# A change to a kernel

A Trainium2 kernel in Tile. Each change is traced through the code before it is run; then its result is given, and at the end why.

## The reference

~~~python
import math
import jax, jax.numpy as jnp
from jax import lax
import numpy as np
D_MODEL = 1024
BATCH = 1
SEQ = 1024
DEPTH = 2
N_META = 16
CHUNK = 64
N_PAD = (-N_META) % CHUNK
DN_HEADS = 4
DN_HEAD_DIM = 128
DN_WIDTH = DN_HEADS * DN_HEAD_DIM
SC_GROUPS = 4
SC_WIDTH = D_MODEL - DN_WIDTH
MIX_WIDTH = DN_WIDTH + SC_WIDTH
DN_CONV = 3
SC_CONV = 3
D_FF = ((-(-8 * D_MODEL // 3) + 255) // 256) * 256
RMS_EPS = 1e-6
L2_EPS = 1e-6
IN_SIZES = (3 * DN_WIDTH, DN_WIDTH, 2 * DN_HEADS, 2 * DN_HEADS, SC_WIDTH, SC_WIDTH, SC_WIDTH)
IN_WIDTH = 4 * DN_WIDTH + 4 * DN_HEADS + 3 * SC_WIDTH
kernel_name = "hymba_gdn_shortconv_encoder"
def rmsnorm(x, w):
    xf = x.astype(jnp.float32)
    y = xf * lax.rsqrt(jnp.mean(xf * xf, axis=-1, keepdims=True) + RMS_EPS)
    return (y * w.astype(jnp.float32)).astype(x.dtype)
def l2norm(x):
    xf = x.astype(jnp.float32)
    return xf * lax.rsqrt(jnp.sum(xf * xf, axis=-1, keepdims=True) + L2_EPS)
def depthwise_conv_centred(x, w):
    K, C = w.shape
    return lax.conv_general_dilated(
        x, w.astype(x.dtype)[:, None, :], window_strides=(1,),
        padding=[(K // 2, K // 2)], dimension_numbers=('NWC', 'WIO', 'NWC'),
        feature_group_count=C)
def chunk_gated_delta_rule(q, k, v, g, beta):
    Bsz, T, H, Dk = q.shape
    Dv = v.shape[-1]
    N = T // CHUNK
    def to_chunks(t):
        return jnp.swapaxes(t.reshape((Bsz, N, CHUNK) + t.shape[2:]), 2, 3)
    q = to_chunks(q) * (Dk ** -0.5)
    k = to_chunks(k)
    v = to_chunks(v)
    g = to_chunks(g)
    beta = to_chunks(beta)
    G = jnp.cumsum(g, axis=-1)
    incl = jnp.tril(jnp.ones((CHUNK, CHUNK), dtype=bool))
    strict = jnp.tril(jnp.ones((CHUNK, CHUNK), dtype=bool), -1)
    decay_mat = jnp.exp(jnp.where(incl, G[..., :, None] - G[..., None, :], -jnp.inf))
    kb = k * beta[..., None]
    vb = v * beta[..., None]
    M = jnp.where(strict, jnp.einsum('bnhid,bnhjd->bnhij', kb, k) * decay_mat, 0.0)
    A = M + jnp.eye(CHUNK, dtype=M.dtype)
    u = lax.linalg.triangular_solve(A, vb, left_side=True, lower=True, unit_diagonal=True)
    w = lax.linalg.triangular_solve(A, kb * jnp.exp(G)[..., None], left_side=True, lower=True,
                                    unit_diagonal=True)
    attn = jnp.einsum('bnhid,bnhjd->bnhij', q, k) * decay_mat
    q_dec = q * jnp.exp(G)[..., None]
    k_dec = k * jnp.exp(G[..., -1:] - G)[..., None]
    g_last = jnp.exp(G[..., -1])
    def step(S, inp):
        u_c, w_c, qd_c, kd_c, a_c, gl_c = inp
        v_new = u_c - jnp.einsum('bhcd,bhde->bhce', w_c, S)
        o = jnp.einsum('bhcd,bhde->bhce', qd_c, S) + jnp.einsum('bhij,bhje->bhie', a_c, v_new)
        S = S * gl_c[..., None, None] + jnp.einsum('bhcd,bhce->bhde', kd_c, v_new)
        return S, o
    S0 = jnp.zeros((Bsz, H, Dk, Dv), jnp.float32)
    xs = tuple(jnp.moveaxis(t, 1, 0) for t in (u, w, q_dec, k_dec, attn, g_last))
    _, o = lax.scan(step, S0, xs)
    o = jnp.transpose(o, (1, 0, 3, 2, 4))
    return o.reshape(Bsz, T, H, Dv)
def hybrid_mixer(h, w_in, conv_qkv_w, a_log, dt_bias, dn_norm_w, sc_conv_w, w_out):
    Bsz, L, _ = h.shape
    proj = h @ w_in.astype(h.dtype)
    idx = list(np.cumsum(IN_SIZES)[:-1])
    qkv, z, b_raw, a_raw, sc_b, sc_c, sc_h = jnp.split(proj, idx, axis=-1)
    qkv = jax.nn.silu(depthwise_conv_centred(qkv, conv_qkv_w))
    q, k, v = jnp.split(qkv, 3, axis=-1)
    q = l2norm(q.reshape(Bsz, L, DN_HEADS, DN_HEAD_DIM))
    k = l2norm(k.reshape(Bsz, L, DN_HEADS, DN_HEAD_DIM))
    v = v.reshape(Bsz, L, DN_HEADS, DN_HEAD_DIM).astype(jnp.float32)
    beta = jax.nn.sigmoid(b_raw.astype(jnp.float32)).reshape(Bsz, L, 2, DN_HEADS)
    g = -jnp.exp(a_log.astype(jnp.float32)) * jax.nn.softplus(
        a_raw.astype(jnp.float32).reshape(Bsz, L, 2, DN_HEADS) + dt_bias.astype(jnp.float32))
    def lpad(t):
        return jnp.pad(t, ((0, 0), (N_PAD, 0)) + ((0, 0),) * (t.ndim - 2))
    def flip(t):
        return jnp.flip(t, axis=1)
    qp, kp, vp, gp, bp = lpad(q), lpad(k), lpad(v), lpad(g), lpad(beta)
    o_fwd = chunk_gated_delta_rule(qp, kp, vp, gp[:, :, 0], bp[:, :, 0])
    o_bwd = flip(chunk_gated_delta_rule(flip(qp), flip(kp), flip(vp),
                                        flip(gp[:, :, 1]), flip(bp[:, :, 1])))
    o = (o_fwd + o_bwd)[:, N_PAD:]
    o = o * lax.rsqrt(jnp.mean(o * o, axis=-1, keepdims=True) + RMS_EPS)
    zf = z.astype(jnp.float32).reshape(Bsz, L, DN_HEADS, DN_HEAD_DIM)
    o = (o * dn_norm_w.astype(jnp.float32) * jax.nn.silu(zf)).reshape(Bsz, L, DN_WIDTH)
    o = o.astype(h.dtype)
    y_sc = sc_b * depthwise_conv_centred(sc_c * sc_h, sc_conv_w)
    mix = jnp.concatenate([o, y_sc], axis=-1)
    return mix @ w_out.astype(h.dtype)
def swiglu(h, w_gate_up, w_down):
    gate, up = jnp.split(h @ w_gate_up.astype(h.dtype), 2, axis=-1)
    return (jax.nn.silu(gate) * up) @ w_down.astype(h.dtype)
def setup_inputs(seed: int = 0) -> dict:
    key = jax.random.key(seed)
    ks = jax.random.split(key, 16)
    f32 = jnp.float32
    x = jax.random.normal(ks[0], (BATCH, SEQ, D_MODEL), f32)
    meta_tokens = jax.random.normal(ks[1], (N_META, D_MODEL), f32)
    norm1_w = 1.0 + 0.01 * jax.random.normal(ks[2], (DEPTH, D_MODEL), f32)
    w_in = jax.random.normal(ks[3], (DEPTH, D_MODEL, IN_WIDTH), f32) * D_MODEL ** -0.5
    conv_qkv_w = jax.random.normal(ks[4], (DEPTH, DN_CONV, 3 * DN_WIDTH), f32) * DN_CONV ** -0.5
    a_log = jnp.log(jax.random.uniform(ks[5], (DEPTH, 2, DN_HEADS), f32, minval=1.0, maxval=16.0))
    dt = jnp.exp(jax.random.uniform(ks[6], (DEPTH, 2, DN_HEADS), f32,
                                    minval=math.log(1e-3), maxval=math.log(1e-1)))
    dt_bias = dt + jnp.log(-jnp.expm1(-dt))
    dn_norm_w = 1.0 + 0.01 * jax.random.normal(ks[7], (DEPTH, DN_HEAD_DIM), f32)
    sc_conv_w = jax.random.normal(ks[8], (DEPTH, SC_CONV, SC_WIDTH), f32) * SC_CONV ** -0.5
    w_out = jax.random.normal(ks[9], (DEPTH, MIX_WIDTH, D_MODEL), f32) * MIX_WIDTH ** -0.5
    norm2_w = 1.0 + 0.01 * jax.random.normal(ks[10], (DEPTH, D_MODEL), f32)
    w_gate_up = jax.random.normal(ks[11], (DEPTH, D_MODEL, 2 * D_FF), f32) * D_MODEL ** -0.5
    w_down = jax.random.normal(ks[12], (DEPTH, D_FF, D_MODEL), f32) * D_FF ** -0.5
    final_norm_w = 1.0 + 0.01 * jax.random.normal(ks[13], (D_MODEL,), f32)
    return {"x": x, "meta_tokens": meta_tokens, "norm1_w": norm1_w, "w_in": w_in,
            "conv_qkv_w": conv_qkv_w, "a_log": a_log, "dt_bias": dt_bias,
            "dn_norm_w": dn_norm_w, "sc_conv_w": sc_conv_w, "w_out": w_out,
            "norm2_w": norm2_w, "w_gate_up": w_gate_up, "w_down": w_down,
            "final_norm_w": final_norm_w}
def reference(x, meta_tokens, norm1_w, w_in, conv_qkv_w, a_log, dt_bias, dn_norm_w,
              sc_conv_w, w_out, norm2_w, w_gate_up, w_down, final_norm_w):
    Bsz = x.shape[0]
    meta = jnp.broadcast_to(meta_tokens.astype(x.dtype)[None], (Bsz, N_META, D_MODEL))
    h = jnp.concatenate([meta, x], axis=1)
    for l in range(DEPTH):
        h = h + hybrid_mixer(rmsnorm(h, norm1_w[l]), w_in[l], conv_qkv_w[l], a_log[l],
                             dt_bias[l], dn_norm_w[l], sc_conv_w[l], w_out[l])
        h = h + swiglu(rmsnorm(h, norm2_w[l]), w_gate_up[l], w_down[l])
    h = rmsnorm(h, final_norm_w)
    return h[:, N_META:]
_drawn_inputs = setup_inputs
def setup_inputs(seed=0):
    import zlib
    import numpy as np
    out = dict(_drawn_inputs(seed))
    spreads = {}
    factors = {'meta_tokens': 2.865,
     'norm1_w': 3.116,
     'dn_norm_w': 8.0,
     'norm2_w': 6.153,
     'final_norm_w': 5.486}
    for name, (base, spread) in spreads.items():
        noise = np.random.default_rng([zlib.crc32(name.encode()), seed]).standard_normal(out[name].shape)
        drawn = base * np.exp(spread * noise) if base else spread * noise
        out[name] = __import__('jax').numpy.asarray(drawn.astype(out[name].dtype))
    for name, factor in factors.items():
        out[name] = (out[name] * factor).astype(out[name].dtype)
    return out
~~~

## The kernel

This version passes the check below. Parts that the changes do not touch are left out, as marked.

~~~python
from contextlib import ExitStack
import concourse.bass as bass
import concourse.tile as tile
from concourse import mybir
from concourse._compat import with_exitstack
F32 = mybir.dt.float32
F32R = mybir.dt.float32r
BF16 = mybir.dt.bfloat16
AF = mybir.ActivationFunctionType
ALU = mybir.AluOpType
DEPTH = 2
D = 1024
KT = 8
NMETA = 16
L = 1040
H = 4
HD = 128
FT = 22
# ... lines 19 to 26 left out
FULL = [(0, 348), (348, 694), (694, 1040)]
TAIL = [(16, 528), (528, 1040)]
LATE = [(14, 356), (356, 698), (698, 1040)]
NP = FT // 2
BLOCKS = (3, 3, 3, 2)
@with_exitstack
def trunk(ctx: ExitStack, tc: tile.TileContext, xT, w_in, w_ba, w_out, w_gu, w_dn,
          par_d, alog_d, dtb_d, cst_d, eye_d, out):
    nc = tc.nc
    sb = ctx.enter_context(tc.tile_pool(name="sb", bufs=1))
    wp = ctx.enter_context(tc.tile_pool(name="wp", bufs=3))
    dram = ctx.enter_context(tc.tile_pool(name="dram", bufs=1, space=bass.MemoryType.DRAM))
    psp = ctx.enter_context(tc.tile_pool(name="psp", bufs=2, space=bass.MemoryType.PSUM))
    cnt = [0]
    def nm(p):
        cnt[0] += 1
        return f"{p}_{cnt[0]}"
    def big(tag, dt=F32):
        return sb.tile([128, 4, L], dt, tag=tag, name=nm(tag))
    def row(tag, dt=F32, bufs=1):
        return sb.tile([128, L], dt, tag=tag, bufs=bufs, name=nm(tag))
    def t2k(tag):
        return sb.tile([128, 4, 128], F32, tag="ck2", bufs=5, name=nm(tag))
    def c4k(tag="c"):
        return sb.tile([128, L], F32, tag="c", bufs=2, name=nm(tag))
    def bank(tag):
        return psp.tile([128, 512], F32, tag=tag, bufs={"acc": 3, "a": 1, "f": 2, "b": 2}[tag], name=nm("p" + tag))
    def pa():
        return bank("a")
    turn = [0]
    def pacc():
        return bank("acc")
    def pwide():
        turn[0] += 1
        return bank(("acc", "f", "acc", "f", "acc")[turn[0] % 5])
    def pfirst():
        turn[0] += 1
        return bank(("f", "f", "acc")[turn[0] % 3])
    dep = mybir.DependencyInfo(mybir.DependencyClass.Sync, mybir.DependencyReason.DATA)
    def after(ins, prev):
        if prev is not None:
            tc.add_manual_dep(ins.ins, prev.ins.name, dep, reason="order")
        return ins
    def at_prio(p):
        tc.cur_priority = p
    mm = nc.tensor.matmul
    act = nc.scalar.activation
    tt = nc.vector.tensor_tensor
    stt = nc.vector.scalar_tensor_tensor
    ts = nc.vector.tensor_scalar
    ptt = nc.gpsimd.tensor_tensor
    dma = nc.sync.dma_start
    adma = nc.scalar.dma_start
    qdma = nc.gpsimd.dma_start
    par = sb.tile([128, P_W], F32, name="par")
    dma(par, par_d)
    ones = sb.tile([128, 128], F32, name="ones")
    nc.vector.memset(ones, 1.0)
    epsc = sb.tile([128, 1], F32, name="epsc")
    act(out=epsc, in_=ones[:, 0:1], func=AF.Copy, scale=EPS)
    spin = bank("a")
# ... lines 88 to 94 stand in the diff
        if raw is None:
            raw = wp.tile([128, WK, 128], F32, tag="raw", bufs=2, name=nm("raw"))
        dma(raw[:, 0:kk, :], src)
        lastw[0] = act(out=hi, in_=raw[:, 0:kk, :], func=AF.Copy)
        lastw[1] = tt(out=lo, in0=raw[:, 0:kk, :], in1=hi.bitcast(F32), op=ALU.subtract)
    def wload(src, nk):
        res = []
        step = min(nk, WK)
        for k0 in range(0, nk, step):
            kk = min(step, nk - k0)
            hi = wp.tile([128, WK, 128], F32R, tag="whi", name=nm("whi"))
            lo = wp.tile([128, WK, 128], F32R, tag="wlo", name=nm("wlo"))
            wsplit(src[:, k0:k0 + kk, :], hi[:, 0:kk, :], lo[:, 0:kk, :])
            for k in range(kk):
                res.append((hi[:, k, :], lo[:, k, :]))
        return res
    def dense_by_halves(ws, xs, chunks, evac, tags):
        banks = [bank(t) for t in tags]
        K = len(xs)
        for a in range(0, K, K // 2):
            for ps, (n0, n1) in zip(banks, chunks):
                for k in range(a, a + K // 2):
                    (wh, wl), (xh, xl) = ws[k], xs[k]
                    mm(ps[:, :n1 - n0], wh, xh[:, n0:n1], start=(k == 0), stop=False)
                    mm(ps[:, :n1 - n0], wh, xl[:, n0:n1], start=False, stop=False)
# ... lines 120 to 126 stand in the diff
    def dense(ws, xs, chunks, evac, pool=None):
        for (n0, n1) in chunks:
            n = n1 - n0
            ps = (pool or pacc)()
            K = len(xs)
            here = tc.cur_priority
            if mmp[0] is not None:
                at_prio(mmp[0])
            for k in range(K):
                (wh, wl), (xh, xl) = ws[k], xs[k]
                mm(ps[:, :n], wh, xh[:, n0:n1], start=(k == 0), stop=False)
                mm(ps[:, :n], wh, xl[:, n0:n1], start=False, stop=False)
                mm(ps[:, :n], wl, xh[:, n0:n1], start=False, stop=(k == K - 1))
            if mmp[0] is not None:
                mmp[0] = tc.cur_priority
                at_prio(here)
            here = tc.cur_priority
            if evp[0] is not None:
                at_prio(evp[0])
            evac(ps[:, :n], n0, n1)
# ... lines 147 to 153 stand in the diff
    def split_scaled(h, wcol, xh, xl):
        act(out=xh, in_=h, func=AF.Copy, scale=wcol)
        return stt(out=xl, in0=h, scalar=wcol, in1=xh.bitcast(F32), op0=ALU.mult, op1=ALU.subtract)
    def add_sq(h, ss, first, add=nc.vector.tensor_tensor, dve=False, prev=None):
        if first:
            after(act(out=ss, in_=h, func=AF.Square), prev)
        else:
            sq = c4k("sq")[:, 0:h.shape[1]]
            if dve:
                after(tt(out=sq, in0=h, in1=h, op=ALU.mult), prev)
            else:
                after(act(out=sq, in_=h, func=AF.Square), prev)
            add(out=ss, in0=ss, in1=sq, op=ALU.add)
    cols = {}
    spread = [None]
    def final_scale(parts):
        nt = sum(t.shape[1] for t in parts[0]) // 128
        ps = bank("a")
        for j in range(nt):
            for i, ts_ in enumerate(parts):
                t = ts_[j // 2][:, 128 * (j % 2):128 * (j % 2) + 128]
                mm(ps[:, j:j + 1], t, ones[:, 0:1], start=(i == 0), stop=(i == len(parts) - 1))
        r = sb.tile([128, 4], F32, tag="st", bufs=2, name=nm("rt"))[:, 0:nt]
        act(out=r, in_=ps[:, 0:nt], func=AF.Sqrt, scale=1.0 / D, bias=cols["eps"])
        nc.vector.reciprocal(out=r, in_=r)
        dg = t2k("dg")[:, 0:nt, :]
        spread[0] = tt(out=dg, in0=ident.unsqueeze(1).to_broadcast([128, nt, 128]), in1=r.unsqueeze(2).to_broadcast([128, nt, 128]), op=ALU.mult)
        bc = bank("b")
        for j in range(nt):
            mm(bc[:, 128 * j:128 * j + 128], ones, dg[:, j, :], start=True, stop=True)
        return bc[:, 0:128 * nt]
    def finish_bc(ss, n0, n1, dst, ps=None):
        e = (n1 - n0) // 4
        sums = ps is None
        ps = bank("a") if sums else ps
        for j in range(4 if sums else 0):
            mm(ps[32 * j:32 * j + 32, 0:e], ones[:, 0:32], ss[:, n0 + e * j:n0 + e * j + e], start=True, stop=True, skip_group_check=True)
        r = c4k("r")[:, 0:e]
        act(out=r, in_=ps[:, 0:e], func=AF.Sqrt, scale=1.0 / D, bias=cols["eps"])
        nc.vector.reciprocal(out=r, in_=r)
        dma(dst[:, 0:e], r.rearrange("(a b) c -> a b c", b=32)[:, 0, :])
        if 4 * e == L:
            dma(ss[:, n0:n1], dst.rearrange("a e -> (a e)").partition_broadcast(128))
        else:
            dma(ss[:, n0:n1].rearrange("p (a e) -> p a e", a=4), dst[:, 0:e].partition_broadcast(128))
    S = [(("a0", "a1", "a2"), "a3"), (("b0", "b1", "b2"), "b3")]
    def new_x(tags):
        (t0, t1, t2), r = tags
        A, B, C = big(t0, F32R), big(t1, F32R), big(t2, F32R)
        R = [row(r, F32R, 3) for _ in range(3)] + [row(r + "f", F32R)]
        return [(A[:, k, :], B[:, k, :]) for k in range(4)] + [(C[:, k, :], R[k]) for k in range(4)]
    x = new_x(S[0])
    h0 = [big(S[1][0][0]), big(S[1][0][1])]
    ss = row("rstd")
    hv = [h0[m // 4][:, m % 4, :] for m in range(KT)]
    lasts = []
    pre = {}
    for m in range(KT):
        cs = FULL if m == 0 else [(0, L)]
        for (n0, n1) in cs:
            dma(hv[m][:, n0:n1], xT[m][:, n0:n1])
# ... lines 215 to 231 left out
    jobs.extend([None, lambda: first_sums(0), lambda: first_sums(4)])
# ... lines 233 to 252 left out
    for l in range(DEPTH):
# ... lines 254 to 275 left out
        def conv(src, dst, wc, prev=None, a=0):
            b = a + 2 if a else 0
            after(act(out=dst[:, b:L], in_=src[:, b:L], func=AF.Copy, scale=pcol(wc + 1)), prev)
# ... lines 279 to 320 left out
                tt(out=sv[0][:, 36 * d:36 * d + 36].rearrange("p (c h) -> p c h", c=9), in0=psv[:, :, 1, 4 * d:4 * d + 4],
                   in1=dtb[:, l, 4 * d:4 * d + 4].unsqueeze(1).to_broadcast([128, 9, 4]), op=ALU.add)
                ts(out=sv[0][:, 72 + 36 * d:108 + 36 * d].rearrange("p (c h) -> p c h", c=9), in0=psv[:, :, 0, 4 * d:4 * d + 4], scalar1=-1.0, scalar2=None, op0=ALU.mult)
            act(out=sv[1], in_=sv[0], func=AF.Abs)
            act(out=sv[1], in_=sv[1], func=AF.Exp, scale=-1.0)
            ts(out=sv[2], in0=sv[1], scalar1=2.0, scalar2=None, op0=ALU.add)
            nc.vector.reciprocal(out=sv[2], in_=sv[2])
            tt(out=sv[1], in0=sv[1], in1=sv[2], op=ALU.mult)
            tt(out=sv[2], in0=sv[1], in1=sv[1], op=ALU.mult)
            ts(out=sv[3], in0=sv[2], scalar1=1.0 / 17.0, scalar2=None, op0=ALU.mult)
            for q in (15, 13, 11, 9, 7, 5, 3):
                stt(out=sv[3], in0=sv[3], scalar=1.0 / q, in1=sv[2], op0=ALU.add, op1=ALU.mult)
            stt(out=sv[3], in0=sv[3], scalar=1.0, in1=sv[1], op0=ALU.add, op1=ALU.mult)
            ts(out=sv[0], in0=sv[0], scalar1=0.0, scalar2=None, op0=ALU.max)
            stt(out=sv[0], in0=sv[3], scalar=2.0, in1=sv[0], op0=ALU.mult, op1=ALU.add)
            nA = scr[:, 600:608]
            act(out=nA, in_=alog[:, l, :], func=AF.Exp)
            ts(out=nA, in0=nA, scalar1=-1.0, scalar2=None, op0=ALU.mult)
            for d in range(2):
                tt(out=g[:, d], in0=sv[0][:, 36 * d:36 * d + 36].rearrange("p (c h) -> p c h", c=9),
                   in1=nA[:, 4 * d:4 * d + 4].unsqueeze(1).to_broadcast([128, 9, 4]), op=ALU.mult)
                ts(out=g[:, d, 0, :], in0=g[:, d, 0, :], scalar1=mask16, scalar2=None, op0=ALU.mult)
            psG = bank("b")
            for d in range(2):
                mm(psG[:, 36 * d:36 * d + 36], (utri, ltri)[d], fl(g)[:, 36 * d:36 * d + 36], start=True, stop=True)
            mm(psG[:, 72:144], ones, fl(g), start=True, stop=True)
            ts(out=fl(negG), in0=psG[:, 0:72], scalar1=-1.0, scalar2=None, op0=ALU.mult)
            psT = bank("b")
            nc.tensor.transpose(psT[0:72, 0:128], fl(negG), ident)
            grows = gt[0:72, 2, 0:128]
            nc.vector.tensor_copy(grows, psT[0:72, 0:128])
            dma(gd, grows)
            tt(out=fl(nGb), in0=fl(negG), in1=sv[0][:, 72:144], op=ALU.subtract)
            act(out=fl(negE), in_=psG[:, 0:72], func=AF.Exp)
            ts(out=fl(negE), in0=fl(negE), scalar1=-1.0, scalar2=None, op0=ALU.mult)
            tt(out=fl(bkd), in0=psG[:, 72:144], in1=fl(nGb), op=ALU.add)
            act(out=fl(bkd), in_=fl(bkd), func=AF.Exp)
            act(out=fl(gl), in_=psG[:, 72:144], func=AF.Exp)
            return g, negG, nGb, negE, gl, bkd
        kq = {"q": big(Y[0][1]), "k": big(Y[0][0])}
        QT, KTt = kq["q"], kq["k"]
        if last:
            nc.gpsimd.memset(QT[:, :, 0:16], 0.0)
        def normalise(dst, l2, r):
            r4 = row(Y[1] + "f")[:, 0:260]
            act(out=r4, in_=l2[:, 0:260], func=AF.Sqrt, scale=1.0, bias=epsc)
            nc.vector.reciprocal(out=r4, in_=r4)
            for h in range(H):
                qdma(rnd[r + h].rearrange("(a c) -> a c", a=4), r4.rearrange("(a b) c -> a b c", b=32)[:, h, :])
            for h in range(H):
                bc = c4k("bc")
                qdma(bc, rnd[r + h].partition_broadcast(128))
                tt(out=dst[:, h, :], in0=dst[:, h, :], in1=bc, op=ALU.mult)
        B = [slice(32 * b, 32 * b + 32) for b in range(4)]
        def to_tokens(src, half, col, q, prev=None):
            s0 = 16 + 512 * half
            kt = t2k("kt").rearrange("p a b -> p (a b)")
            after(nc.vector.transpose(out=kt, in_=src[:, s0:s0 + 512]), prev)
            for a in range(4):
                q(vkd[1 + 4 * half:5 + 4 * half, :, col[0], col[1] + 32 * a:col[1] + 32 * a + 32].rearrange("c (b i) j -> i (c b) j", i=32),
                  kt[B[a]].rearrange("i (t j) -> i t j", j=32))
# ... lines 382 to 392 stand in the diff
        dtd = dram.tile([9, 2, 128, 512], F32, name=nm("dtd"))
        Pd, Pv = [], []
        Z0 = P0
        def span(c):
            return (16, 0) if c == 0 else (128, 16 + 128 * (c - 1))
        ptm = []
        def chunk_p(c):
            if not Pd:
                Pd.extend(sb.tile([128, 4 * L], F32, tag=f"P{d}", name=nm("P")) for d in range(2))
                Pv.extend(p[:, 0:4096].rearrange("p (q i) -> p q i", i=128) for p in Pd)
                p_ = sb.tile([128, 4 * L], F32, tag=Y[0][2], name=nm("ptm"))
                ptm.extend(p_[:, 512 * i:512 * i + 512].rearrange("p (h i) -> p h i", h=4) for i in range(8))
            n, s0 = span(c)
            kk = bank("b").rearrange("p (h i) -> p h i", h=4)
            for h in range(H):
                mm(kk[0:n, h, 0:n], KTt[:, h, s0:s0 + n], KTt[:, h, s0:s0 + n], start=True, stop=True)
            for d in (dirs0 if c == 0 else (0, 1)):
                gr = ptm[(2 * c + d) % 8]
                qdma(gr[0:n, :, 0:n], gd[36 * d + 4 * c:36 * d + 4 * c + 4, 0:n].partition_broadcast(n))
                tt(out=gr[0:n, :, 0:n], in0=gr[0:n, :, 0:n], in1=off[0:n, d, 0:n].unsqueeze(1).to_broadcast([n, 4, n]), op=ALU.add)
                for h in range(H):
                    act(out=gr[0:n, h, 0:n], in_=gr[0:n, h, 0:n], func=AF.Exp, scale=-1.0, bias=nGb[0:n, d, c, h:h + 1])
                adma(dtd[c, d].rearrange("p (h i) -> p h i", h=4)[0:n, :, 0:n], gr[0:n, :, 0:n])
                dst = P0[d] if c == 0 else Pv[d][:, 4 * c - 4:4 * c, :]
                tt(out=dst, in0=kk[0:n, :, 0:n], in1=gr[0:n, :, 0:n], op=ALU.mult)
            if c == 8:
                mrow = row(Y[1] + "f")
                for d in dirs0:
                    meta(d, mrow[32 * d:32 * d + 4, 0:768].rearrange("p (w a b) -> p w a b", w=3, a=16))
        def meta(d, mt):
            Wm, Zm, Tm = (mt[:, i] for i in range(3))
            qdma(m0d[d, 0].rearrange("h j i -> j h i"), P0[d])
            qdma(Wm, m0d[d, 0])
            qdma(Zm, eye_d[0:4, :, :][:, 0:16, 0:16])
            for s in (range(15, 0, -1) if d == 0 else range(0, 15)):
                r0, r1, a0, a1 = (0, s, s, 16) if d == 0 else (s + 1, 16, 0, s + 1)
                sh = [4, r1 - r0, a1 - a0]
                ptt(out=Tm[:, r0:r1, a0:a1], in0=Wm[:, r0:r1, s:s + 1].to_broadcast(sh), in1=Zm[:, s:s + 1, a0:a1].to_broadcast(sh), op=ALU.mult)
                ptt(out=Zm[:, r0:r1, a0:a1], in0=Zm[:, r0:r1, a0:a1], in1=Tm[:, r0:r1, a0:a1], op=ALU.subtract)
            qdma(m0d[d, 1], Zm)
            qdma(P0[d], m0d[d, 1].rearrange("h j i -> j h i"))
        def chunk_a(c):
            n, s0 = span(c)
            qk = bank("b").rearrange("p (h i) -> p h i", h=4)
            low(lambda: [mm(qk[0:n, h, 0:n], KTt[:, h, s0:s0 + n], QT[:, h, s0:s0 + n], start=True, stop=True) for h in range(H)])
            if c > 0:
                raw = t2k("qk")
                act(out=raw, in_=qk, func=AF.Copy)
                dma(qkd[c], raw.rearrange("p a b -> p (a b)"))
                return
            for d in dirs0:
                dt_ = t2k("dt")
                adma(dt_[0:n, :, 0:n], dtd[c, d].rearrange("p (h i) -> p h i", h=4)[0:n, :, 0:n])
                tt(out=at0[d], in0=qk[0:n, :, 0:n], in1=dt_[0:n, :, 0:n], op=ALU.mult)
        tmp0 = []
        subs = {}
        Tm = None
        def sub_start():
            nonlocal Tm
            tmp0.append(big(Y[0][2]))
            Tm = sb.tile([128, 2, 128], F32, tag="off", name=nm("Tm")).rearrange("p a b -> p (a b)")
            v = [tmp0[0][:, i, 0:1024] for i in range(4)]
            for d in range(2):
# ... lines 456 to 461 left out
                subs[d] = W, Xi
        def substitute(d):
            W, Xi = subs[d]
            prev = subs.get("end")
            for j in (range(0, 31) if d == 0 else range(31, 0, -1)):
# ... lines 467 to 469 left out
                after(tt(out=t, in0=W[:, i0:i1, j:j + 1].to_broadcast(sh), in1=Xi[:, j:j + 1, a0:a1].to_broadcast(sh), op=ALU.mult), prev)
                prev = None
                subs["end"] = tt(out=Xi[:, i0:i1, a0:a1], in0=Xi[:, i0:i1, a0:a1], in1=t, op=ALU.subtract)
        def invert(d):
            P_ = Pv[d]
            W, Xi = subs[d]
# ... lines 476 to 480 left out
            for b in range(4):
                act(out=P_[B[b], :, B[b]], in_=ZB[B[b]], func=AF.Copy)
            pairs = [(0, 1), (2, 3)] if d == 0 else [(3, 2), (1, 0)]
            QS = tmp[:, 2, 0:1024].rearrange("p (q c) -> p q c", q=32)
            X64 = tmp[:, 0:2, :].rearrange("p a b -> p (a b)")[:, 0:2048].rearrange("p (q c) -> p q c", q=32)
            halves = [slice(0, 16), slice(16, 32)]
            def fb(c):
                return bank("fb"[d]).rearrange("p (q c) -> p q c", c=c)
            def first():
                for qs in halves:
                    ps = fb(32)
                    low(lambda: [mm(ps[B[s], q - qs.start, :], P_[B[f], q, B[s]], XB[B[f], q, :], start=True, stop=True, skip_group_check=True)
                                 for q in range(qs.start, qs.stop) for (f, s) in pairs])
                    for (f, s) in pairs:
                        act(out=QS[B[s], qs, :], in_=ps[B[s]], func=AF.Copy, scale=-1.0)
            def second():
                for qs in halves:
                    ps = fb(32)
                    low(lambda: [mm(ps[B[f], q - qs.start, :], QS[B[s], q, :], P_[B[s], q, B[s]], start=True, stop=True, skip_group_check=True)
                                 for q in range(qs.start, qs.stop) for (f, s) in pairs])
                    for (f, s) in pairs:
                        act(out=P_[B[f], qs, B[s]], in_=ps[B[f]], func=AF.Copy)
            def third():
                f, s = pairs[0]
                fo, so = 32 * (f % 2), 32 * (s % 2)
                for qs in halves:
                    ps = fb(32)
                    low(lambda: [mm(ps[B[s], q - qs.start, :], P_[B[s], q, B[s]], QS[B[s], q, :], start=True, stop=True) for q in range(qs.start, qs.stop)])
                    act(out=X64[B[s], qs, fo:fo + 32], in_=ps[B[s]], func=AF.Copy)
                    nc.vector.tensor_copy(X64[B[f], qs, fo:fo + 32], XB[B[f], qs, :])
                    nc.vector.tensor_copy(X64[B[s], qs, so:so + 32], XB[B[s], qs, :])
                    nc.vector.memset(X64[B[f], qs, so:so + 32], 0.0)
            F_, S_ = (slice(0, 64), slice(64, 128)) if d == 0 else (slice(64, 128), slice(0, 64))
            def merges(a, b):
                pa_, pb_ = (fb(64) if q is not None else None for q in (a, b))
                def products():
                    for q in range(8):
                        if a is not None:
                            mm(pa_[S_, q, :], P_[F_, 8 * a + q, S_], X64[F_, 8 * a + q, :], start=True, stop=True)
                        if b is not None:
                            mm(pb_[F_, q, :], X64[S_, 8 * b + q, :], P_[S_, 8 * b + q, S_], start=True, stop=True)
                low(products)
                if a is not None:
                    act(out=X64[S_, 8 * a:8 * a + 8, :], in_=pa_[S_], func=AF.Copy, scale=-1.0)
                if b is not None:
                    act(out=P_[F_, 8 * b:8 * b + 8, S_], in_=pb_[F_], func=AF.Copy)
            steps = [(0, None), (1, 0), (2, 1), (3, 2), (None, 3)]
            return [first, second, third] + [lambda a=a, b=b: merges(a, b) for a, b in steps]
        l2s = {}
        def sums(which, q, sq_):
            if which not in l2s:
                l2s[which] = bank("f")
            for j, (n0, n1) in enumerate([(260 * j, 260 * j + 260) for j in range(4)]):
                mm(l2s[which][32 * j:32 * j + 32, :n1 - n0], sel[:, 3 - q:35 - q], sq_[:, n0:n1], start=(q == 0), stop=(q == 3), skip_group_check=True)
            if q == 3 and which == "k":
                normalise(KTt, l2s["k"], 4)
            elif q == 3:
                query_lengths(l2s["q"])
        def query_lengths(l2):
            r4 = t2k("r4").rearrange("p a b -> p (a b)")[:, 0:260]
            nc.vector.tensor_copy(r4, l2[:, 0:260])
# ... lines 542 to 547 stand in the diff
            def turn():
                ps = pa()
                low(lambda: nc.tensor.transpose(ps[:, 0:36], rows, ident[0:36, 0:36]))
                ts(out=g[:, 0].rearrange("p c h -> p h c"), in0=ps[:, 0:36].rearrange("p (h c) -> p h c", h=4), scalar1=HD * EPS, scalar2=HD * EPS * EPS, op0=ALU.mult, op1=ALU.add)
            jobs.append(turn)
        def lengths(which, q, row_, buf):
            b = 16 if last and which == "q" else 0
            act(out=row_[:, b:L], in_=row_[:, b:L], func=AF.Silu)
            act(out=buf, in_=row_, func=AF.Square)
            jobs.append(lambda: sums(which, q, buf))
        seq = (4, 5, 6, 7, 0, 1, 2, 3)
        for pos, i in enumerate(seq):
            hh = pos % 4
            if pos == 2:
                gate_weights()
                evp[0] = base - 60000
            t = trow()
            late = pos < (2, 1)[l]
            if l > 0 and pos == 0:
                dense_by_halves(wload(w_in[l, i], KT), x, FULL, to_row_late(t), first_banks)
            else:
                inproj(i, to_row_late(t) if late else to_row(t), pfirst if l == 0 and pos == 1 else None, qchunks if i < 4 else FULL)
            def convolved(hi=None, lo=None, i=i, hh=hh, t=t, late=late):
                if late:
                    after(tt(out=t, in0=t, in1=rstd, op=ALU.mult), lo)
                dst = (QT if i < 4 else KTt)[:, hh, :]
                conv(t, dst, P_CV + 3 * i, hi, q0 if i < 4 else 0)
                if i >= 4:
                    lengths("k", hh, dst, t)
            if l == 0 and pos == 0:
                held = convolved
                continue
            if l == 0 and pos == 1:
                pre[seq[2]] = wload(w_in[l, seq[2]], KT)
                held(*lastw)
            convolved()
            if pos == 2:
                g, negG, nGb, negE, gl, bkd = gates()
            nxt = seq[pos + 1] if pos < 7 else 8
            if nxt not in pre:
                pre[nxt] = wload(w_in[l, nxt], KT)
            if pos == 3:
                jobs2.extend([None, None, None] + [lambda c=c: chunk_p(c) for c in range(9)])
        for hh in range(4):
            lengths("q", hh, QT[:, hh, :], c4k("sq"))
        qs_ = jobs[-4:]
        del jobs[-4:]
        jobs.extend([None, None, None, lambda: [f() for f in qs_]])
        assert not jobs2
        sub_start()
        substitute(0)
        mmp[0] = base + 1000000
        def z_tile(m):
            t = trow()
            inproj(12 + m, to_row(t), chunks=ochunks)
            t = t[:, o0:L]
            act(out=t, in_=t, func=AF.Silu)
            nc.gpsimd.tensor_scalar(out=t, in0=t, scalar1=pcol(P_DN), scalar2=1.0, op0=ALU.mult, op1=ALU.mult)
            dma(szd[m][:, o0:L], t)
        def low(f):
            here = tc.cur_priority
            at_prio(mmp[0])
            f()
            mmp[0] = tc.cur_priority
            at_prio(here)
        def v_store(i, v, c0):
            ps = pa()
            if c0 == 0:
                low(lambda: nc.tensor.transpose(ps[0:16, 0:128], v[:, 0:16], ident))
                vm = t2k("vm")[0:16, 0, :]
                here = tc.cur_priority
                at_prio(evp[0])
                nc.vector.tensor_copy(vm, ps[0:16, 0:128])
                evp[0] = tc.cur_priority
                at_prio(here)
                dma(vkd[0, 0:16, 0, i * 128:(i + 1) * 128], vm)
            else:
                vt = v[:, 16 + 128 * (c0 - 1):16 + 128 * (c0 + 3)]
                for c in range(4):
                    low(lambda: nc.tensor.transpose(ps[:, c * 128:(c + 1) * 128], vt[:, 128 * c:128 * c + 128], ident))
                act(out=vt, in_=ps, func=AF.Copy)
                adma(vkd[c0:c0 + 4, :, 0, i * 128:(i + 1) * 128].rearrange("c p e -> p c e"), vt.rearrange("p (c e) -> p c e", c=4))
# ... lines 630 to 638 stand in the diff
                jobs3.extend([None] * (2 * l) + invert(0))
            inproj(8 + i, to_row(t))
            v = trow() if i % 2 == 0 else row(Y[1] + "f")
            conv(t, v, P_CV + 3 * (8 + i))
            act(out=v, in_=v, func=AF.Silu)
            jobs.extend([lambda i=i, v=v, c0=c0: v_store(i, v, c0) for c0 in (0, 1, 5)])
        def sc_tile(i):
            t0 = trow()
            inproj(16 + 3 * i, to_row(t0), chunks=qchunks)
            ptt(out=t0[:, q0:L], in0=t0[:, q0:L], in1=rstd[:, q0:L], op=ALU.mult)
            def times(t):
                def f(ps, n0, n1):
                    tt(out=t[:, n0:n1], in0=ps, in1=t[:, n0:n1], op=ALU.mult)
                return f
            inproj(17 + 3 * i, times(t0), chunks=qchunks)
            t2 = trow()
            conv(t0, t2, P_SC + 3 * i, a=q0)
            if i < 3:
                t1 = trow()
                inproj(18 + 3 * i, to_row(t1), chunks=ochunks)
                ptt(out=t2[:, o0:L], in0=t2[:, o0:L], in1=t1[:, o0:L], op=ALU.mult)
                dma(yd[i][:, o0:L], t2[:, o0:L])
            else:
                ptt(out=t2[:, o0:L], in0=t2[:, o0:L], in1=rstd[:, o0:L], op=ALU.mult)
                inproj(18 + 3 * i, times(t2), chunks=ochunks)
            return t2
        y3 = None
        for j, q in enumerate((4, 5, 0, 6, 7, 1, 2, 3)):
            if j == 3:
                jobs3.extend(invert(1))
            if q < 4:
                y3 = sc_tile(q)
            else:
                z_tile(q - 4)
            if j == 0:
# ... lines 674 to 680 stand in the diff
        St = [t2k("S") for _ in range(2)]
        vvs = [c4k("vv") for _ in range(2)]
        bk = [[bank("f"), bank("f")], [bank("b"), bank("b")]]
        fin = row(Y[1] + "f")
        nfin = [0]
        done = set()
        def v4(t, p=128):
            return t[0:p].rearrange("p (h e) -> p h e", h=4)
        def scan_step(d, c, first, final):
            n = 16 if c == 0 else 128
            s0 = 0 if c == 0 else 16 + 128 * (c - 1)
            base = d * 2048
            V, K, A, Dt = (rec[:, base + 512 * i:base + 512 * i + 512].rearrange("p (h e) -> p h e", h=4) for i in range(4))
            need_o = not (c == 0 and d == 0)
            again = need_o and (c == 0 or c in done)
            Qs = [QT[:, h, s0:s0 + n] for h in range(4)]
            ob = None
            if again:
                ob = fin[:, 512 * (nfin[0] % 2):512 * (nfin[0] % 2) + 512]
                nfin[0] += 1
            dma(V[0:n].rearrange("p h e -> p (h e)"), vkd[c, 0:n, 0, :])
            if not final:
                dma(K[0:n].rearrange("p h e -> p (h e)"), vkd[c, 0:n, 1, :])
            if c > 0:
                dma(A.rearrange("p h e -> p (h e)"), qkd[c])
                dma(Dt.rearrange("p h e -> p (h e)"), dtd[c, d])
                Zs = [Pv[d][:, (c - 1) * 4 + h, :] for h in range(4)]
                As = [A[:, h, :] for h in range(4)]
                if again:
                    dma(ob, od[c])
            else:
                Zs = [Z0[d][:, h, :] for h in range(4)]
                As = [at0[d][:, h, :] for h in range(4)]
            b0, b1 = (v4(t) for t in bk[d])
            vv = vvs[d]
            vn, vs = v4(vv[:, 0:512]), v4(vv[:, 512:1024])
            if first:
                r = V
            else:
                ks = b0
                for h in range(H):
                    mm(ks[0:n, h, :], KTt[:, h, s0:s0 + n], St[d][:, h, :], start=True, stop=True)
                r = vn
                for h in range(H):
                    stt(out=r[0:n, h, :], in0=ks[0:n, h, :], scalar=negE[0:n, d, c, h:h + 1], in1=V[0:n, h, :], op0=ALU.mult, op1=ALU.add)
            vr = b1
            for h in range(H):
                mm(vr[0:n, h, :], Zs[h], r[0:n, h, :], start=True, stop=True)
            if c > 0:
                tt(out=A, in0=A, in1=Dt, op=ALU.mult)
            if need_o and not first:
                qs = b0
                for h in range(H):
                    mm(qs[0:n, h, :], Qs[h], St[d][:, h, :], start=True, stop=True)
                if again and c > 0:
                    for h in range(H):
                        o_ = v4(ob)[0:n, h, :]
                        stt(out=o_, in0=qs[0:n, h, :], scalar=negE[0:n, d, c, h:h + 1], in1=o_, op0=ALU.mult, op1=ALU.subtract)
                else:
                    e = negE[0:n, d, c, :].unsqueeze(2).to_broadcast([n, 4, 128])
                    tt(out=(v4(ob) if again else Dt)[0:n], in0=qs[0:n], in1=e, op=ALU.mult)
# ... lines 742 to 848 left out
        def half(ap, z):
# ... lines 850 to 863 left out
        def out_part(z, m):
            dense(out_weights(m), os_, hcut[z], add_h(m), pwide)
            v, sv = half(hr[m][:, o0:L], z), half(ss[:, o0:L], z)
# ... lines 867 to 877 left out
        def t_split(T, src, z, k0):
            hi, lo = (t[:, k0:k0 + 2, :].rearrange("p k (g e) -> p k g e", g=2) for t in T)
            s = half(src[:, k0:k0 + 2, o0:L], z)
            act(out=hi, in_=s, func=AF.Copy)
            tt(out=lo, in0=s, in1=hi.bitcast(F32), op=ALU.subtract)
        def hx(k, z):
            return half(hr[k][:, o0:L], z)
# ... lines 885 to 927 left out
        def part(t, z, j):
            v = half(t[:, o0:L], z)
# ... lines 930 to 1077 left out
        def b_load(fh, z, i):
# ... lines 1079 to 1081 left out
            dma(to.rearrange("p (g e) -> p g e", g=2), half(ad[NP * fh + i][:, o0:L], z))
# ... lines 1083 to 1132 left out
        for f in range(FT):
# ... lines 1134 to 1140 left out
            end = f == FT - 1
            if f >= NE:
                W["A11"] = w_op(A11)
            if end:
# ... lines 1145 to 1151 left out
            for n, a in ([("S3", A21), ("A22", A22), ("S4", s2t)] if end else
# ... lines 1153 to 1165 left out
            def p3(j):
                prod(ps["c", j], W["S4"], T["B22"], j, False)
                (gadd if end else gset)(ps["c", j], j)
            def p6(j):
                prod(ps["b", j], W["S2"], T["T2"], j, True)
                (gset if end else gadd)(ps["b", j], j)
# ... lines 1172 to 1186 left out
            if end:
# ... lines 1188 to 1201 left out
            if f < NP:
                tt(out=gv[:, 0:NB].rearrange("p (g e) -> p g e", g=2), in0=half(uv, 1), in1=half(uv, 0), op=ALU.subtract)
# ... lines 1204 to 1209 left out
        def squares(q, z):
            v, sv = hx(q, z), half(ss[:, o0:L], z)
# ... lines 1212 to 1220 left out
        def split_next(q, z):
            xh, xl = (half(t[:, o0:L], z) for t in x[q])
            split_scaled(hx(q, z), par[:, (l + 1) * P_L + P_N1 + q:(l + 1) * P_L + P_N1 + q + 1], xh, xl)
        def next_rows(q):
            if q == 0:
                x.clear()
                A = big(Y[0][0], F32R)
                x.extend((A[:, 2 * k, :], A[:, 2 * k + 1, :]) for k in range(2))
            elif q == 2:
                R = [row(Y[1], F32R, 3) for _ in range(3)] + [row(Y[1] + "f", F32R)]
                x.extend((R[2 * k], R[2 * k + 1]) for k in range(2))
            else:
                B, C = big(Y[0][1], F32R), big(Y[0][2], F32R)
                x.extend((t[:, 2 * k, :], t[:, 2 * k + 1, :]) for t in (B, C) for k in range(2))
# ... lines 1235 to 1264 left out
        def scaled(bc, pieces, rows=range(KT), prev=None):
            for m in rows[::2]:
                for q in (m, m + 1):
                    for i, (n0, n1) in enumerate(pieces):
                        v = hr[q][:, n0:n1]
                        after(tt(out=v, in0=bc[:, 256 * i:256 * i + 256], in1=v, op=ALU.mult), prev)
# ... lines 1271 to 1289 left out
        for u, (p, b, m) in enumerate(UNITS):
            if b == 1 and p in FIRST:
                dh, z = FIRST[p]
                q = 4 * dh + m
                after(dma(hx(q, z), half(hd[q][:, o0:L], z)), unit_end)
# ... lines 1295 to 1343 left out
def layout(**inp):
# ... lines 1345 to 1349 left out
    def tiles(w, kt):
        d, k, m = w.shape
        return np.ascontiguousarray(w.reshape(d, kt, 128, m // 128, 128).transpose(0, 3, 2, 1, 4))
# ... lines 1353 to 1405 left out
~~~

## The check

Each version is built for the chip and then run in the instruction-level simulator with its race detector on. The run must end, and the outputs must be finite and agree with the reference within bounds. A version can fail by a data race, a semaphore race, a deadlock, NaN or inf, wrong values, a read of memory that it has not written, or a refusal by the build. The simulator fills memory that was never written with NaN and refuses most reads of bytes that still belong to an earlier tile. Tile gives a tile its slot at its first write; tiles of one tag take their slots in the order in which the code first writes them, while other ready work may be reordered; a deadlock over slots is found when the kernel is built.

## Change 1, to the kernel above

~~~diff
--- before.py
+++ after.py
@@ -88,7 +88,7 @@
     [mm(spin[:, 0:128], ones, ones, start=True, stop=True) for _ in range(13)]
     mmp = [None]
     evp = [None]
-    jobs, jobs2, jobs3 = [], [], []
+    jobs, jobs2, jobs3, jobs4 = [], [], [], []
     lastw = [None, None]
     def wsplit(src, hi, lo, raw=None):
         kk = src.shape[1]
@@ -120,7 +120,7 @@
                     mm(ps[:, :n1 - n0], wl, xh[:, n0:n1], start=False, stop=(k == K - 1))
                 if a > 0:
                     evac(ps[:, :n1 - n0], n0, n1)
-                    for q in (jobs, jobs2, jobs3):
+                    for q in (jobs, jobs2, jobs3, jobs4):
                         f = q.pop(0) if q else None
                         if f is not None:
                             f()
@@ -147,7 +147,7 @@
             if evp[0] is not None:
                 evp[0] = tc.cur_priority
                 at_prio(here)
-            for q in (jobs, jobs2, jobs3):
+            for q in (jobs, jobs2, jobs3, jobs4):
                 f = q.pop(0) if q else None
                 if f is not None:
                     f()
@@ -382,11 +382,11 @@
         def k_turn(h, half):
             if half is None:
                 kt = t2k("kt")[:, :, 0:32]
-                after(nc.vector.transpose(out=kt, in_=KTt[:, :, 0:32]), subs["end"])
+                after(nc.vector.transpose(out=kt, in_=KTt[:, :, 0:32]), None)
                 for a in range(4):
                     dma(vkd[0, 0:16, 1, :].rearrange("i (h a j) -> a i h j", h=4, a=4)[a], kt[32 * a:32 * a + 16])
             else:
-                to_tokens(KTt[:, h, :], half, (1, 128 * h), dma, subs["end"])
+                to_tokens(KTt[:, h, :], half, (1, 128 * h), dma)
         at0 = [sb.tile([16, 4, 16], F32, tag=f"at0{d}", name=nm("at0")) for d in range(2)]
         P0 = [sb.tile([16, 4, 16], F32, tag=f"P0{d}", name=nm("P0")) for d in range(2)]
         dirs0 = [0] if last else [0, 1]
@@ -542,6 +542,7 @@
             for h in range(H):
                 qdma(rnd[h].rearrange("(a c) -> a c", a=4), r4.rearrange("(a b) c -> a b c", b=32)[:, h, :])
             rows = t2k("rows").rearrange("p a b -> p (a b)")[0:36, 0:128]
+            nc.gpsimd.memset(rows, 0.0)
             for h in range(H):
                 qdma(rows[9 * h:9 * h + 1, 0:16], rnd[h:h + 1, 0:16])
                 qdma(rows[9 * h + 1:9 * h + 9, :], rnd[h, 16:L].rearrange("(c p) -> c p", p=128))
@@ -630,9 +631,9 @@
         ca = [0, 1, 8, 2, 7, 3, 6, 4, 5]
         for i in range(4):
             t = trow()
-            if i == 0:
+            if i == 3:
                 turns = [(0, None)] + [(h, half) for half in range(2) for h in range(H)]
-                jobs2.extend([lambda n=n: [k_turn(*a) for a in turns[2 * n:2 * n + 2]] for n in range(5)] + [None])
+                jobs4.extend([lambda a=a: k_turn(*a) for a in turns])
             if i == 2:
                 jobs2.extend([None if last and c == 0 else lambda c=c: chunk_a(c) for c in ca])
             if i == 3:
@@ -674,7 +675,7 @@
                 substitute(1)
         mmp[0] = None
         evp[0] = None
-        assert not (jobs or jobs2 or jobs3)
+        assert not (jobs or jobs2 or jobs3 or jobs4)
         top = tc.cur_priority
         rec = sb.tile([128, 4 * L], F32, tag=Y[0][2], name=nm("rec"))
         O = QT
~~~

### Trace

Step 1, the hunks in order.
- A fourth list, `jobs4`, is created beside `jobs, jobs2, jobs3`.
- `dense_by_halves` and `dense` each pop one entry from `jobs4` per evacuation, after the other three lists.
- `k_turn` loses its `subs["end"]` edges: `after(..., None)`, and `to_tokens(..., dma)` with its default `prev=None`. It touches KTt, tag "ck2" (5 slots) and DRAM `vkd`.
- `query_lengths` gains `nc.gpsimd.memset(rows, 0.0)` on a [36, 128] F32 view of a ck2 tile.
- The nine turns move from i == 0 (five jobs of at most two, plus None, in `jobs2`) to i == 3 (nine single jobs in `jobs4`).
- The final assert also covers `jobs4`.

Step 2, names and binding. `jobs4` is made in `trunk` before `dense` is defined, and the tuples read it at call time. The lambda binds `a=a`, so each entry keeps its own pair. `turns` is `[(0, None)]` plus 2 × 4 pairs, nine entries: (0,None), (0,0), (1,0), (2,0), (3,0), (0,1) to (3,1). The old slices `turns[2n:2n+2]` for n = 0..4 covered the same nine. The same set of `vkd[..., 1, ...]` bytes is therefore written: row 0 for the 16 meta tokens, chunks 1 to 4 for half 0, chunks 5 to 8 for half 1.

Step 3, is `jobs4` empty at the assert? It is filled at i == 3 before `inproj(8 + i, to_row(t))`. That projection has no chunk argument; the body of `inproj` is not printed, but elsewhere FULL, three ranges, is the full set. Three pops give (0,None), (0,0), (1,0). Then `z_tile(0)` and `z_tile(1)` run over `ochunks`, which must have at least two ranges because the width they cover is 1040 or 1024 and a bank holds 512 columns. That gives at least four more pops, seven in all. `sc_tile(0)` has three projections of at least two chunks each, so the rest go by its first projection. Five more tiles follow. The list ends empty well before the assert.

Step 4, does removing entries from `jobs2` shift `chunk_a`? The old list held 5 + 1 = 6 entries, consumed by the six chunks of i = 0 and i = 1, so the nine `chunk_a` entries added at i == 2 started on its first chunk. Now `jobs2` is empty at that point (`assert not jobs2` stands before the loop), and `chunk_a` again starts on the first chunk of i == 2. The timing of `chunk_a`, `invert` and `v_store` is unchanged, so bank "b" passes from `chunk_a` to `invert(1)` (added at j == 3) as before.

Step 5, do the dropped edges carry data ordering? `subs["end"]` names the last subtraction of `substitute`, which writes Xi, a view within `tmp0` and its neighbours. `k_turn` reads KTt and writes a fresh ck2 tile; neither is Xi or W. KTt was written by `conv`, `lengths` and `normalise` (`tt(out=dst[:, h, :], ...)`), all earlier in the code and through the tile, so the read-after-write edges are tracked automatically. The edge was only a placement of DVE work. `after` with `prev` None returns without adding a dependency, so no null argument reaches the builder. `subs["end"]` is still read with `subs.get` inside `substitute`, and is not needed by `k_turn` any more.

Step 6, is KTt still intact and K in DRAM in time? KTt lives until `scan_step`, whose `mm(ks..., KTt[:, h, s0:s0 + n], ...)` reads it after the loop. No printed line between i == 3 and the scan writes it. `scan_step` loads `vkd[c, 0:n, 1, :]` after the assert, so every `k_turn` write precedes it in code order. The allocation of `vkd` is left out; the writers and readers use the same handle as before, on the same sync queue for K. Queue order alone would not order the two DMAs, but the tracked dependency puts a completion wait on the load. Only the distance between them has shrunk, and the order in the code has not.

Step 7, slots of "ck2". Could the new interleaving close a cycle? During i = 1 the first chunk runs the combined sums job if no earlier job is left in `jobs` (the earlier contents are partly unseen): r4, then rows. `turn` is then appended behind the three `v_store(0)` entries. Tiles between rows and `turn` are now the `vm` of i = 0 and, when not last, the two `dt` tiles of `chunk_a(0)` at i == 2: three tiles. With rows that is four slots of five. Formerly pairs of `kt` tiles came in between as well, so the pressure while rows is held is lower.

From i == 3 the per-chunk order is `vm` or nothing, `raw` from `chunk_a`, then `kt`. Each `kt` is released after four DMAs that wait on one DVE transpose of ready data. Each `raw` is released after one DMA, and `vm` after one DMA. None of those releases waits on a later ck2 tile: `raw` needs bank "b" and a matmul on ready operands, and `vm` needs bank "a" only. `kt` takes no PSUM at all. A `kt` first write waits behind the earlier `raw` write, which depends on nothing that waits for `kt`. No cycle is found. `St` comes after all of them.

Step 8, the added memset. Its operand is partitions 0 to 35 and 128 fp32 columns of SBUF, legal for GpSimd, which may not touch PSUM but writes SBUF. Neighbours on Pool: before it, four `qdma` writes of `rnd` from r4; after it, eight `qdma` writes into parts of `rows`. The danger is the memset landing after a DMA, since issue order is not completion order. The Trainium skill says completion, not issue order, is what a dependent access must wait on; the overlap of `rows[9 * h:9 * h + 1, 0:16]` and `rows[9 * h + 1:9 * h + 9, :]` with the memset is a write-after-write on one tile, and the tracking supplies the wait.

Does the memset wipe anything needed? It stands before the loop of loads. After them, rows 0, 9, 18, 27 hold data in columns 0:16 and zeros in 16:128, and the other 32 rows hold data throughout. The transpose reads all 36 × 128, now all written. In `turn` the zeros become `HD * EPS * EPS` in g on partitions 16 to 127 of chunk 0: finite, where formerly those columns had no writer on the page.

Step 9, the slot claim of rows now comes from the memset rather than the first DMA. It has no data input, so it may run before the `rnd` stores, but only after r4's first write, by tag order. r4 is released by its four DMAs, which need only r4's copy and not rows. If Pool executes the memset ahead of them while waiting for a slot, that slot belongs to a tile older than r4 by up to four places; their releases are transfers or reads already ahead in the code. Nothing printed makes them depend on r4's stores.

Step 10, PSUM and space. No tile tag or shape is added; `jobs4` is host state. Bank "a", "b" and "f" users keep their order, since `k_turn` uses none. DVE transposes read and write SBUF with the same shapes as before, [128, 512] and [128, 4, 32].

Step 11, weighing. Nothing found is certain or probable as a fault. The residual risk is a schedule change on ck2 or in left-out lines. The riskiest new access is the memset over a tile that DMAs then partly fill; it is closed by its place before `for h in range(H): qdma(rows[...])` and the tracked write-after-write. The forecast is that the version passes.

Verdict before the run: it passes the check (chance of passing: 88 in 100).

### Result

The version passed the check. It also gave the right result on a Trainium2 chip.

## Why change 1 passed

A near version produced NaN or inf:

~~~text
NonfiniteError: pa_204_1805 has 448 nan elements, 9.722222222222223%
~~~

From that version to this one:

~~~diff
--- before.py
+++ after.py
@@ -543,4 +543,5 @@
                 qdma(rnd[h].rearrange("(a c) -> a c", a=4), r4.rearrange("(a b) c -> a b c", b=32)[:, h, :])
             rows = t2k("rows").rearrange("p a b -> p (a b)")[0:36, 0:128]
+            nc.gpsimd.memset(rows, 0.0)
             for h in range(H):
                 qdma(rows[9 * h:9 * h + 1, 0:16], rnd[h:h + 1, 0:16])
~~~

The easiest place to break is the transpose of `rows`, which reads all 36 × 128 elements. The loop of loads writes only columns 0:16 of rows 0, 9, 18 and 27, so 4 × 112 = 448 elements have no other writer. `nc.gpsimd.memset(rows, 0.0)` stands before those loads and covers every element; the loads then overwrite their parts in tracked order.

The near version differs by that line alone. Its message counts 448 NaN elements, 9.72 % of 4608 = 128 × 36, exactly these holes after the transpose into `ps[:, 0:36]`. The deciding rule is the checker's statement that unwritten memory holds NaN.

The earlier kernel lacked the memset yet passed. There, three chunks of i == 0 ran six `k_turn` calls, whose `kt` tiles went through "ck2" slots before `rows` took one. Leftover finite values likely filled the holes. This change moves those turns to i == 3, so `rows` can meet a slot never filled there. Which slot it took is not shown.

The trace in hindsight. Step 8 decided it: it lists the columns that the loads leave out and closes them with the memset. It did not see that the rest of the change made the memset necessary. One slip, in step 7: "pairs of `kt` tiles came in between" should be one pair and one single, three tiles, since the fifth old job held one turn; its conclusion of lower pressure stands. Steps 3 and 9 lean on left-out lines, the body of `inproj`, `ochunks` and earlier "ck2" users. The pass settles the slot doubt of steps 7 and 9 for the build, and the chip run gave the right result.

To carry over. When jobs that use a shared pool tag are moved later, check every partly written tile of that tag that is read whole: leftover values from the moved jobs may have been filling its holes.
